# A change to a kernel

A Trainium2 kernel in raw Bass. Each change is traced through the code before it is run; then its result is given, and at the end why.

## The inputs

From the reference program:

~~~python
D_MODEL = 2048
BATCH = 1
SEQ = 256
DEPTH = 2
POOL_WIDTH = D_MODEL // 2
POOL_WINDOWS = (2, 4, 8, 16)
POOL_GROUP = POOL_WIDTH // len(POOL_WINDOWS)
HEAD_DIM = 128
N_HEADS = (D_MODEL - POOL_WIDTH) // HEAD_DIM
N_KV = 2
GROUP_SIZE = N_HEADS // N_KV
ATT_WIDTH = N_HEADS * HEAD_DIM
KV_WIDTH = N_KV * HEAD_DIM
CMP_LEN = 32
CMP_STRIDE = 16
SLC_LEN = 64
SLC_TOPK = 16
WIN = 512
Q_BLOCK = 128
SLC_Q_CHUNK = 32
D_FF = -(-8 * D_MODEL // (3 * 256)) * 256
IN_COLS = POOL_WIDTH + ATT_WIDTH + 6 * KV_WIDTH + 3 * N_HEADS
NORM_EPS = 1e-6
NEG_INF = -1e30
FORCE_BONUS = 1e3
kernel_name = "hymba_pool_nsa_alibi_adaln_block"
_drawn_inputs = setup_inputs
def setup_inputs(seed: int = 0) -> dict:
    key = jax.random.key(seed)
    ks = jax.random.split(key, 17)
    f32 = jnp.float32
    nrm = lambda k, shape, s: jax.random.normal(k, shape, f32) * s
    L = DEPTH
    return {
        "x": nrm(ks[0], (BATCH, SEQ, D_MODEL), 1.0),
        "c": nrm(ks[1], (BATCH, D_MODEL), 1.0),
        "w_ada": nrm(ks[2], (L, D_MODEL, 6 * D_MODEL), 0.5 * D_MODEL ** -0.5),
        "b_ada": nrm(ks[3], (L, 6 * D_MODEL), 0.02),
        "norm_g": 1.0 + nrm(ks[4], (L, 2, D_MODEL), 0.05),
        "w_in": nrm(ks[5], (L, D_MODEL, IN_COLS), D_MODEL ** -0.5),
        "q_gain": 1.0 + nrm(ks[6], (L, HEAD_DIM), 0.05),
        "k_gain": 1.0 + nrm(ks[7], (L, 3, HEAD_DIM), 0.05),
        "pe_cmp": nrm(ks[8], (L, 2, CMP_LEN, HEAD_DIM), 0.5),
        "w_cmp1": nrm(ks[9], (L, 2, CMP_LEN * HEAD_DIM, HEAD_DIM), (CMP_LEN * HEAD_DIM) ** -0.5),
        "w_cmp2": nrm(ks[10], (L, 2, HEAD_DIM, HEAD_DIM), HEAD_DIM ** -0.5),
        "w_pool": nrm(ks[11], (L, len(POOL_WINDOWS), POOL_GROUP, POOL_GROUP), POOL_GROUP ** -0.5),
        "pool_scale": 1.0 + nrm(ks[12], (L, POOL_WIDTH), 0.05),
        "w_out": nrm(ks[13], (L, D_MODEL, D_MODEL), D_MODEL ** -0.5),
        "w_gate_up": nrm(ks[14], (L, D_MODEL, 2 * D_FF), D_MODEL ** -0.5),
        "w_down": nrm(ks[15], (L, D_FF, D_MODEL), D_FF ** -0.5),
    }
def setup_inputs(seed=0):
    import zlib
    import numpy as np
    out = dict(_drawn_inputs(seed))
    spreads = {}
    factors = {'q_gain': 8.0, 'k_gain': 8.0, 'pool_scale': 4.175}
    for name, (base, spread) in spreads.items():
        noise = np.random.default_rng([zlib.crc32(name.encode()), seed]).standard_normal(out[name].shape)
        drawn = base * np.exp(spread * noise) if base else spread * noise
        out[name] = __import__('jax').numpy.asarray(drawn.astype(out[name].dtype))
    for name, factor in factors.items():
        out[name] = (out[name] * factor).astype(out[name].dtype)
    return out
~~~

## The kernel

This version passes the check below. Parts that the changes do not touch are left out, as marked.

~~~python
from collections import namedtuple
from contextlib import ExitStack
import numpy as np
import concourse.bass as bass
from concourse import mybir
ALU = mybir.AluOpType
ACT = mybir.ActivationFunctionType
F32 = mybir.dt.float32
F32R = mybir.dt.float32r
I32 = mybir.dt.int32
X = mybir.AxisListType.X
P = 128
D, T, DEPTH = 2048, 256, 2
TOKS = T // P
KT = D // P
POOL, HEADS, KV, DH = 1024, 8, 2, 128
# ... lines 17 to 19 left out
CMP_LEN, CMP_STRIDE = 32, 16
# ... lines 21 to 41 left out
TILES = T_MLP + PARTS * PART_TILES + LAST_TILES
# ... lines 43 to 77 left out
S_USE = ordered(
# ... lines 79 to 82 left out
M_USE = ordered(
# ... lines 84 to 86 left out
A_USE = ordered(
# ... lines 88 to 93 left out
B_USE = ordered(
# ... lines 95 to 156 left out
    last, out = {}, []
# ... lines 158 to 170 left out
        n, before = last.get(s, (0, None))
        out.append((s, n, before))
        last[s] = (n + 1, q)
# ... lines 174 to 189 left out
CV = {"pool_scale": 0, "q_gain": 8, "k_gain": 9, "pe": 12}
# ... lines 191 to 196 left out
K_OWN = K_FOLD + BLK
# ... lines 198 to 217 left out
def pool_matrices():
    out = np.zeros((P, len(POOL_WINDOWS), 3 * P), np.float32)
    t = np.arange(T)
    for i, w in enumerate(POOL_WINDOWS):
        count = np.minimum(t + 1, w)
        m = np.where((t[:, None] <= t[None, :]) & (t[:, None] > t[None, :] - w), 1.0 / count[None, :], 0.0)
        m = m - np.eye(T)
        out[:, i, :T] = m[:P]
        out[:, i, T:] = m[P:, P:]
# ... lines 227 to 237 left out
    def __init__(self, sem, per_layer, per_part=0, start=0):
        self.sem, self.per_layer, self.per_part, self.start = sem, per_layer, per_part, start
    def at(self, here, n):
        return here.value(n + self.start, self.per_layer, self.per_part)
class Bank:
    def __init__(self, tile, full, free):
        self.tile, self.full, self.free = tile, full, free
def build(nc, x_in, x_turned, stream, w_ada, vec, vec_all, c_row, const, gate_row, out):
    ctx = ExitStack()
    with ctx:
        def sb(name, shape, dt=F32):
            return ctx.enter_context(nc.sbuf_tensor(name, shape, dt))
        def count(name, per_layer=0, per_part=0, start=0):
            return Count(ctx.enter_context(nc.semaphore(name)), per_layer, per_part, start)
# ... lines 252 to 255 left out
        h_hi, h_lo = sb("h_hi", [P, KT, T], F32R), sb("h_lo", [P, KT, T], F32R)
        a_hi, a_lo = sb("a_hi", [P, PART_KT, T], F32R), sb("a_lo", [P, PART_KT, T], F32R)
# ... lines 258 to 261 left out
        mod = sb("mod", [P, 4, KT])
        half_sum, gate_col = sb("half_sum", [P, GROUP]), sb("gate_col", [P, KT])
        k_sb = sb("k_sb", [P, K_N])
        bufa = sb("bufa", [P, 2, 512])
        bufb = sb("bufb", [P, 2, 512])
        uc = sb("uc", [P, 1024])
        kT = sb("kT", [P, 2, KV, T])
# ... lines 269 to 271 left out
        pooledT = sb("pooledT", [P, 2, T])
# ... lines 273 to 295 left out
        ps = [ctx.enter_context(nc.psum_tensor(f"ps{b}", [P, 512], F32)) for b in range(8)]
# ... lines 297 to 299 left out
        bank_a = Bank(ps[5], count("a_full", a_uses, 3), count("a_free", a_uses, 3, 1))
        bank_b = Bank(ps[6], count("b_full", b_uses, 3), count("b_free", b_uses, 3, 1))
# ... lines 302 to 306 left out
        x_added, turned_landed = [count(f"x_added{n}") for n in range(4)], count("turned_landed")
        root_ready = count("root_ready", 1)
        squares_summed, first_staged, first_h = count("squares_summed"), count("first_staged"), count("first_h")
        cv_landed, nv_landed = count("cv_landed", 16), count("nv_landed")
        hi_ready = count("hi_ready", HALVES, PART_HALVES)
        lo_ready = count("lo_ready", HALVES, PART_HALVES)
        gemm_done = count("gemm_done", 2 * HALVES, 2 * PART_HALVES, 8)
        chunk_free = [count(f"chunk_free{b}", CHUNKS // 2, PART_CHUNKS // 2, 1) for b in range(4)]
# ... lines 315 to 321 stand in the diff
        squared = count("squared", 16, 0, 8)
        silu_done = count("silu_done", 12 * PARTS + 2 * LAST_UP, 12)
        ff_hi = count("ff_hi", 6 * PARTS + LAST_UP, 6)
        cond_ready = count("cond_ready")
        c_landed, ones_ready, c_spread = count("c_landed"), count("ones_ready"), count("c_spread")
        ada_summed = count("ada_summed")
        scale_ready = count("scale_ready")
# ... lines 329 to 334 left out
        dve_step = count("dve_step")
# ... lines 336 to 343 left out
        product = (bufa[:, 0], pooledT[:].rearrange("p k t -> p (k t)"))
# ... lines 345 to 356 left out
        def _(sp):
# ... lines 358 to 361 left out
            def load(n):
                s, cols = n % 4, tile_cols(n % TILES)
# ... lines 364 to 371 left out
                sp.dma_start(raw[s][:, 0:cols], flat[n, :, 0:cols]).then_inc(raw_landed[s].sem, 16)
# ... lines 373 to 402 left out
        def _(pool):
# ... lines 404 to 415 left out
            for layer in range(DEPTH):
                here.layer = layer
                for t in range(TILES):
                    if layer == 0 and t == T_U0:
                        pool.wait_ge(gemm_done.sem, gemm_done.start + 2 * UNSPLIT)
                        pool.wait_ge(h_ready.sem, 8)
# ... lines 422 to 425 left out
                    if layer == 0 and t == 45:
                        pool.wait_ge(bank_b.full.sem, bank_b.full.at(here, B_USE["heads 3"] + 1))
# ... lines 428 to 430 left out
                    if layer == 0 and t in X_AT:
                        n = X_AT.index(t)
                        cols = slice(n * 512, (n + 1) * 512)
                        pool.wait_ge(x_updated.sem, x_updated.at(here, 2 * n + 2))
                        pool.dma_start(x[:, :, cols], x_in.rearrange("(q p) d -> p q d", p=P)[:, :, cols],
                                       accum_op=ALU.add).then_inc(x_added[n].sem, 16)
# ... lines 437 to 440 left out
        def _(pe):
# ... lines 442 to 448 left out
            def window_chunk():
                return [(bank.tile, bank.free.sem, bank.free.at(here, uses["kv"]))
                        for bank, uses in ((bank_s, S_USE), (bank_m, M_USE))]
# ... lines 452 to 472 left out
            def tile(t, banks, rows, first, last, between=None, normed=None):
                passes = ((0, whi), (1, whi), (0, wlo)) if normed is None else ((0, whi), (0, wlo), (1, whi))
                for a in range(2):
                    if normed is not None:
                        pe.wait_ge(norm_hi.sem, norm_hi.at(here, normed + a + 1))
# ... lines 478 to 482 left out
                    for i, (low, w) in enumerate(passes):
                        if w is wlo:
                            pe.wait_ge(lo_ready.sem, lo_ready.at(here, half_of(t) + a + 1))
                        if low and normed is not None:
                            pe.wait_ge(h_ready.sem, h_ready.at(here, normed + a + 1))
# ... lines 488 to 510 left out
            def first_pair(which, t, chunks):
                meet, split = meeting(here.layer, which)[0], 8 * (which - 1)
                for tok in range(TOKS):
                    for i in range(2):
                        for a in range(2):
                            if tok == 0:
                                split_ready(t + i, a)
                            if i == 0:
# ... lines 519 to 521 left out
                                if tok == 0:
                                    pe.wait_ge(early_hi.sem, 2 * meet + a + 1)
                                else:
                                    pe.wait_ge(norm_hi.sem, norm_hi.at(here, split + a + 1))
                                s, cols = (half_of(t) + a) % 4, slice(tok * P, (tok + 1) * P)
# ... lines 527 to 533 left out
                                if tok == 0:
                                    pe.wait_ge(early_h.sem, 2 * meet + a + 1)
                                else:
                                    pe.wait_ge(h_ready.sem, h_ready.at(here, split + a + 1))
# ... lines 538 to 574 left out
            def norm_turn(which, j):
                bank, uses = (bank_a, A_USE) if j % 2 == 0 else (bank_b, B_USE)
                pe.wait_ge(bank.free.sem, bank.free.at(here, uses[f"norm{which} {j}"]))
# ... lines 578 to 590 left out
            def early_turn(layer, which, j):
                bank, uses = (bank_a, A_USE) if j == 0 else (bank_b, B_USE)
                meet, there = meeting(layer, which)[0], layer_of(layer)
                pe.wait_ge(bank.free.sem, bank.free.at(there, uses[f"norm{which} {j}"]))
                pe.wait_ge(early_staged.sem, 2 * meet + j + 1)
                turn_block(bank, j, 0).then_inc(early_turned.sem, 1)
# ... lines 597 to 600 left out
            def norm(which, t0, chunks):
# ... lines 602 to 623 left out
            def first_chunks(chunks):
# ... lines 625 to 643 left out
                pe.wait_ge(h_ready.sem, 8)
            def stage_turn(bank, use, st, tok, n, stage=None):
                stage = bufb[:, tok] if stage is None else stage
                pe.wait_ge(bank.free.sem, bank.free.at(here, use))
# ... lines 648 to 714 left out
            def kcmp_turn():
                pe.wait_ge(bank_a.free.sem, bank_a.free.at(here, A_USE["kcmp"]))
# ... lines 717 to 720 left out
            def cmp_scores(g):
                pe.wait_ge(bank_m.free.sem, bank_m.free.at(here, M_USE[f"cmp scores {g}"]))
                pe.wait_ge(bank_a.free.sem, bank_a.free.at(here, A_USE["kcmp"] + 1))
                pe.wait_ge(bank_a.free.sem, bank_a.free.at(here, A_USE[f"q {g}"] + 1))
                if g == 0:
                    pe.wait_ge(bank_b.free.sem, bank_b.free.at(here, B_USE["q 0"] + 1))
# ... lines 727 to 734 left out
            def scores(n):
                u, g, q, h, nk = step_of(n)
                pe.wait_ge(bank_s.free.sem, bank_s.free.at(here, S_USE[f"scores {n}"]))
                if n == 0:
                    pe.wait_ge(bank_a.free.sem, bank_a.free.at(here, A_USE["q 0"] + 1))
                    pe.wait_ge(bank_b.free.sem, bank_b.free.at(here, B_USE["q 0"] + 1))
                pe.matmul(bank_s.tile[:, 0:2 * nk], qT[:, q, h, :], kT[:, :, g, 0:nk], start=True,
                          stop=True).then_inc(bank_s.full.sem, 1)
            def probs_turn(n):
                u, g, q, h, nk = step_of(n)
                pe.wait_ge(bank_a.free.sem, bank_a.free.at(here, A_USE[f"probs {n}"]))
# ... lines 746 to 756 left out
            def head_out(n):
                u, g, q, h, nk = step_of(n)
                r = n % REP
                if r == 0:
                    pe.wait_ge(bank_b.free.sem, bank_b.free.at(here, B_USE[f"heads {u}"]))
                pe.wait_ge(bank_a.free.sem, bank_a.free.at(here, A_USE[f"probs {n}"] + 1))
# ... lines 763 to 769 left out
                if r == REP - 1:
                    pe.wait_ge(bank_s.free.sem, bank_s.free.at(here, S_USE[f"cmp probs {u}"] + 1))
                    pe.matmul(bank_b.tile[:], vcmp[:, g, :], pcT[:], start=False, stop=True)\
                        .then_inc(bank_b.full.sem, 1)
# ... lines 774 to 801 left out
            def mix(i):
                pe.wait_ge(bank_a.free.sem, bank_a.free.at(here, A_USE[f"mix {i}"]))
# ... lines 804 to 839 left out
            def mlp_part(o, ups, groups, last=False):
                t0, c0 = T_MLP + o * PART_TILES, C_MLP + o * PART_CHUNKS
                def use(k):
# ... lines 843 to 845 left out
                def turn(k):
                    pe.wait_ge(bank_of(k).free.sem, bank_of(k).free.at(here, use(k)))
# ... lines 848 to 850 left out
                    for i in range(2):
                        for tok in range(TOKS):
                            at = (i * TOKS + tok) * P
                            src = tok * 256 + i * P
# ... lines 855 to 864 left out
                for m in range(4 * ups, 4 * ups + (3 if last else 4) * groups):
                    n, g = divmod(m - 4 * ups, groups)
                    if n == 0:
                        for k in (2 * g, 2 * g + 1):
                            pe.wait_ge(bank_of(k).free.sem, bank_of(k).free.at(here, use(k) + 1))
# ... lines 870 to 873 left out
            pe.sem_inc(gemm_done.sem, 8)
            for b in range(4):
                pe.sem_inc(chunk_free[b].sem, 1)
            for bank in (bank_s, bank_m, bank_a, bank_b):
                pe.sem_inc(bank.free.sem, 1)
            pe.sem_inc(bank_b.full.sem, 4)
            pe.sem_inc(bank_b.free.sem, 4)
            for s in range(4):
                pe.sem_inc(raw_free[s].sem, T_Q0[0] // 4)
            pe.wait_ge(ones_ready.sem, 1)
            pe.wait_ge(c_landed.sem, 32)
            for i in range(4):
                pe.matmul(ps[i][:], pooledT[0:1, 0, 0:P], (bufa, bufb)[i // 2][0:1, i % 2, :], start=True, stop=True)\
# ... lines 887 to 889 left out
            for layer in range(DEPTH):
# ... lines 891 to 895 left out
                else:
                    norm(1, T_KV, chunks)
                for i, t in enumerate((*T_Q0, *T_Q1)):
                    if t == 24:
                        hidden_fold()
                        stage_turn(bank_a, A_USE["q 0"], ST_Q0, 0, 4)
                        stage_turn(bank_b, B_USE["q 0"], ST_Q0 + 1, 1, 4)
# ... lines 903 to 925 left out
                for n, tiles in enumerate(T_PASS1):
                    for i, t in enumerate(tiles):
                        attention_side(t)
                        if n == 0 and i == 0:
                            for j in (0, 1):
                                pe.wait_ge(bank_a.free.sem, bank_a.free.at(here, A_USE[f"mix {j}"] + 1))
                        if n == 0 and i == 1:
                            for u in (0, 1):
                                pe.wait_ge(bank_b.free.sem, bank_b.free.at(here, B_USE[f"heads {u}"] + 1))
                        tile(t, chunk(C_PASS1 + n), a_rows(2 * i), i == 0, i == 1, lambda t=t: middle(t))
                for n in range(3):
                    for i in range(2):
                        t = T_PASS2 + 2 * n + i
                        attention_side(t)
                        if n == 0 and i == 0:
                            for j in (2, 3):
                                pe.wait_ge(bank_a.free.sem, bank_a.free.at(here, A_USE[f"mix {j}"] + 1))
                        if n == 0 and i == 1:
                            for u in (2, 3):
                                pe.wait_ge(bank_b.free.sem, bank_b.free.at(here, B_USE[f"heads {u}"] + 1))
# ... lines 946 to 955 left out
        def _(act):
# ... lines 957 to 986 left out
            def copy_window():
                for tok, bank in enumerate((bank_s, bank_m)):
# ... lines 989 to 991 left out
                    act.sem_inc(bank.full.sem, 1)
# ... lines 993 to 995 left out
            def take(bank, use, dst, src, scale=1.0):
                act.wait_ge(bank.full.sem, bank.full.at(here, use + 1))
                act.activation(dst, src, ACT.Copy, scale=scale).then_inc(bank.free.sem, 1)
            def norm(which, t0):
                meet, old = meeting(here.layer, which)
                squares = 6 if which == 2 else 14
                updated = 14 if which == 2 else 16 + 8 * PARTS + 6
                bank_uses = ((bank_a, A_USE), (bank_b, B_USE))
# ... lines 1004 to 1007 left out
                def stage_block(j, tok):
                    return act.activation(bufb[:, j % 2, tok * 256:(tok + 1) * 256],
                                          x[:, tok, j * 256:(j + 1) * 256], ACT.Copy, scale=rs[:, tok:tok + 1])
                def stage(j):
                    stage_block(j, 0)
                    stage_block(j, 1).then_inc(norm_staged.sem, 1)
                def modulate(j, i, src, cols):
                    k = 2 * j + i
                    return act.activation(bufa[:, j % 2, i * T + cols.start:i * T + cols.stop],
# ... lines 1017 to 1022 stand in the diff
                square(squares, 3, 0, updated + 1, old)
                split_hi(t0, 0)
                split_hi(t0, 1)
                act.wait_ge(rs_of_block.sem, 2 * meet + 1)
                for j in range(2):
                    stage_block(j, 0).then_inc(early_staged.sem, 1)
# ... lines 1029 to 1038 stand in the diff
                act.wait_ge(rs_of_block.sem, 2 * meet + 2)
                for j in range(2):
                    stage_block(j, 1).then_inc(norm_staged.sem, 1)
                for j in range(8):
                    bank, uses = bank_uses[j % 2]
                    use = uses[f"norm{which} {j}"]
                    cols = slice(P, T) if j < 2 else slice(0, T)
                    if j % 2 == 0:
                        act.wait_ge(scale_ready.sem, mod_groups(here.layer, which, j))
                    if which == 2 and j == 2:
                        split_hi(t0 + 2, 0)
# ... lines 1050 to 1059 stand in the diff
                        split_hi(t0 + 2, 1)
                    for t in after.get(j, ()):
                        split_hi(t0 + t, 0)
                        split_hi(t0 + t, 1)
            def first_norm():
                act.wait_ge(turned_landed.sem, 16)
                for i in range(8):
                    if i >= 2:
# ... lines 1068 to 1070 left out
                for p in range(8):
                    act.wait_ge(first_staged.sem, p // 2 + 1)
                    act.wait_ge(scale_ready.sem, p + 1)
                    for k in (2 * p, 2 * p + 1):
                        act.activation(xT[:, k, :], xT[:, k, :], ACT.Identity, bias=mod[:, 0, k:k + 1],
                                       scale=mod[:, 1, k:k + 1]).then_inc(first_h.sem, 1)
                    act.wait_ge(first_h.sem, 2 * p + 2)
                    act.activation(h_hi[:, 2 * p:2 * p + 2, :].rearrange("p k t -> p (k t)"),
                                   xT[:, 2 * p:2 * p + 2, :].rearrange("p k t -> p (k t)"), ACT.Copy)\
                        .then_inc(norm_hi.sem, 1)
                act.sem_inc(norm_staged.sem, 8)
                act.sem_inc(hi_ready.sem, UNSPLIT)
# ... lines 1083 to 1088 left out
            def square(i, n, tok, updated, place=here):
                act.wait_ge(x_updated.sem, x_updated.at(place, updated))
                act.wait_ge(squared.sem, squared.at(place, i - 1))
                act.activation(h_hi[:, 8 + 2 * tok:10 + 2 * tok, :].rearrange("p k t -> p (k t)"),
                               x[:, tok, n * 512:(n + 1) * 512], ACT.Square,
                               accum_out=ssq[:, tok, n:n + 1]).then_inc(squared.sem, 1)
            def exp(n):
                u, g, q, h, nk = step_of(n)
                act.wait_ge(bank_s.free.sem, bank_s.free.at(here, S_USE[f"scores {n}"] + 1))
                for b in range(2):
                    row = bufa[:, n % 2, b * nk:(b + 1) * nk]
                    last = act.activation(row, row, ACT.Exp, scale=-1.0, bias=nmax[:, n % 2, b:b + 1],
                                          accum_out=sums[:, n % 2, b:b + 1])
                last.then_inc(exped.sem, 1)
            def weigh(n):
                nk = step_of(n)[4]
                act.wait_ge(fac_ready.sem, fac_ready.at(here, n + 1))
                for b in range(2):
                    row = bufa[:, n % 2, b * nk:(b + 1) * nk]
                    last = act.activation(row, row, ACT.Copy, scale=fac[:, n % 2, b:b + 1])
# ... lines 1109 to 1113 left out
            def heads_to_rows(u):
                g, q = u // TOKS, u % TOKS
                act.wait_ge(bank_b.full.sem, bank_b.full.at(here, B_USE[f"heads {u}"] + 1))
                dst = a_hi[:, 8:12, q * P:(q + 1) * P] if g == 0 else h_hi[:, 0:4, q * P:(q + 1) * P]
                act.activation(dst, bank_b.tile[:].rearrange("p (r t) -> p r t", r=REP), ACT.Copy)\
                    .then_inc(heads_hi.sem, 1)
            def mixed(i):
                act.wait_ge(bank_a.full.sem, bank_a.full.at(here, A_USE[f"mix {i}"] + 1))
                if i % 2 == 1:
                    act.sem_inc(raw_free[T_POOL[i // 2] % 4].sem, 1)
                for d in range(2):
                    k = 2 * i + d
                    last = act.activation(a_hi[:, k, :], bank_a.tile[:, d * T:(d + 1) * T], ACT.Copy,
                                          scale=cv[:, CV["pool_scale"] + k:CV["pool_scale"] + k + 1])
                last.then_inc(mix_hi.sem, 1)
            def period(t, nxt):
# ... lines 1130 to 1132 left out
                if t == 11:
                    copy_selected()
                    for tok, (bank, uses) in enumerate(((bank_a, A_USE), (bank_b, B_USE))):
                        take(bank, uses["kv 0"],
# ... lines 1137 to 1140 left out
                if t == 15:
                    act.wait_ge(bank_s.full.sem, bank_s.full.at(here, S_USE["logits"] + 1))
                    act.sem_inc(raw_free[T_GL % 4].sem, 1)
                    act.wait_ge(blocks_ready.sem, blocks_ready.at(here, 2))
                    act.activation(uc[:, 2 * P:4 * P], bank_s.tile[:, 0:T], ACT.Copy).then_inc(bank_s.free.sem, 1)
                    act.wait_ge(cv_landed.sem, cv_landed.at(here, 16))
                    take_keys(0)
                if t == 17:
                    act.wait_ge(bank_s.full.sem, bank_s.full.at(here, S_USE["gates turned"] + 1))
                    act.activation(gates[:].rearrange("p q h b -> p q (h b)"),
                                   bank_s.tile[:, 0:TOKS * BLK].rearrange("p (q n) -> p q n", q=TOKS)[:, :, 0:24],
                                   ACT.Exp, scale=-1.0).then_inc(bank_s.free.sem, 1)
                    take_keys(1)
                if t == 20:
                    copy_chunk(T_Q0[3], C_Q, lambda tok: bufb[:, tok, :],
                               lambda tok: qT[:, tok, 4:8].rearrange("p h t -> p (h t)"))
                    if here.layer == 0:
                        act.sem_inc(raw_free[T_Q0[3] % 4].sem, 1)
                if t == 22:
                    act.wait_ge(bank_m.full.sem, bank_m.full.at(here, M_USE["hidden"] + 1))
                    act.sem_inc(raw_free[T_CMP1[3] % 4].sem, 1)
                    take(bank_m, M_USE["hidden"], uc[:, 0:2 * P], bank_m.tile[:, 0:2 * P])
                if t == 24:
                    act.wait_ge(bank_m.full.sem, bank_m.full.at(here, M_USE["hidden turned"] + 1))
                    act.activation(hid[:].rearrange("p i n -> p (i n)"), bank_m.tile[:, 0:2 * BLK], ACT.Exp, scale=-1.0)\
                        .then_inc(hid_exp.sem, 1)
                    take_queries(0, ((bank_a, A_USE), (bank_b, B_USE)))
                if t == 27:
                    take(bank_a, A_USE["kcmp"], kcT[:, :, 0:NC],
                         bank_a.tile[:, 0:KV * P].rearrange("p (g c) -> p g c", g=KV)[:, :, 0:NC],
                         cv[:, CV["k_gain"]:CV["k_gain"] + 1])
                if t == 26:
                    copy_chunk(25, C_Q + 1, lambda tok: bufb[:, tok, :], lambda tok: uc[:, tok * 512:(tok + 1) * 512])
                    if here.layer == 0:
                        act.sem_inc(raw_free[T_Q1[3] % 4].sem, 1)
                if 1 <= m <= NSTEP:
                    n = m - 1
                    nk = step_of(n)[4]
                    take(bank_a, A_USE[f"probs {n}"], pT[:, n % 2, 0:2 * nk], bank_a.tile[:, 0:2 * nk])
# ... lines 1180 to 1199 left out
                if t == 28:
                    take_queries(1, ((bank_a, A_USE), (bank_s, S_USE)))
# ... lines 1202 to 1225 left out
            def take_cmp():
                act.wait_ge(bank_m.full.sem, bank_m.full.at(here, M_USE["cmp out"] + 1))
                act.sem_inc(raw_free[T_CMP2 % 4].sem, 1)
# ... lines 1229 to 1235 left out
            def take_cmp_probs(u):
                act.wait_ge(bank_s.full.sem, bank_s.full.at(here, S_USE[f"cmp probs {u}"] + 1))
                for r in range(REP):
                    last = act.activation(pcT[:, r * P:(r + 1) * P], bank_s.tile[:, 0:P], ACT.Copy,
                                          scale=k_sb[:, K_OWN + r:K_OWN + r + 1])
# ... lines 1241 to 1250 left out
            def mlp_part(o, ups, groups, last):
# ... lines 1252 to 1264 left out
                def rows(k):
                    bank, base = (bank_a, A_MLP) if k % 2 == 0 else (bank_b, B_MLP)
# ... lines 1267 to 1285 left out
            for i, part in enumerate((bufa, bufb)):
# ... lines 1287 to 1291 left out
            for layer in range(DEPTH):
# ... lines 1293 to 1295 left out
                else:
                    norm(1, 0)
# ... lines 1298 to 1300 left out
                norm(2, T_MLP)
# ... lines 1302 to 1308 left out
        def _(dve):
            here = Place()
            steps = [0]
            def step():
                steps[0] += 1
                return steps[0]
# ... lines 1315 to 1321 left out
            def ada_sums(halves):
                for q in halves:
# ... lines 1324 to 1333 left out
                    else:
                        which = (SH1, SC1, SH2, SC2).index(vec)
                        whole = mod[:, which, f:f + 1]
# ... lines 1337 to 1343 left out
                    dve.tensor_tensor_reduce(ada_buf[s], ada_buf[s], cond[:, a * ADA_K:(a + 1) * ADA_K], 1.0, start,
                                             ALU.mult, ALU.add, total).then_inc(ada_summed.sem, 1)
# ... lines 1346 to 1348 left out
                    if vec in (SC1, SC2):
                        b = NV_GAIN + (layer * 2 + (vec == SC2)) * KT + first
                        cols = mod[:, which, first:f + 1]
                        dve.wait_ge(ada_summed.sem, q + 1)
                        dve.scalar_tensor_tensor(cols, cols, 1.0, nv[:, b:b + g.n], ALU.add, ALU.mult)\
                            .then_inc(scale_ready.sem, 1)
            def rstd(v, width, done=None):
# ... lines 1356 to 1360 left out
                dve.tensor_scalar(v, v, 1.0 / width, EPS, ALU.mult, ALU.add).then_inc(dve_step.sem, 1)
                dve.wait_ge(dve_step.sem, step())
                inverse_root(v, y, e, done)
            def inverse_root(v, y, e, done):
                def then(i):
                    i.then_inc(dve_step.sem, 1)
                    dve.wait_ge(dve_step.sem, step())
                then(dve.tensor_scalar(y.bitcast(I32), v.bitcast(I32), -0.5, float(0x5f1ffff9), ALU.mult, ALU.add))
                then(dve.tensor_tensor(e, y, y, ALU.mult))
                then(dve.scalar_tensor_tensor(e, e, -0.375 * 0.703952253, v, ALU.mult, ALU.mult))
                then(dve.scalar_tensor_tensor(y, e, 0.375 * 0.703952253 * 2.38924456, y, ALU.add, ALU.mult))
                then(dve.tensor_tensor(e, y, y, ALU.mult))
                then(dve.scalar_tensor_tensor(e, e, 64.0 / 9.0, v, ALU.mult, ALU.mult))
                then(dve.scalar_tensor_tensor(e, e, -10.0 / 3.0, e, ALU.add, ALU.mult))
                last = dve.scalar_tensor_tensor(v, e, 5.0, y, ALU.add, ALU.mult)
# ... lines 1376 to 1379 left out
            def last_times(tok, t, c, place):
# ... lines 1381 to 1384 left out
                dve.tensor_tensor(product[tok], ps[b][:], gate[:, 1536:2048], ALU.mult)\
                    .then_inc(chunk_free[b].sem, 1)
            def last_plus(tok, c, place):
# ... lines 1388 to 1392 left out
                dve.tensor_tensor(xs, xs, product[tok], ALU.add).then_inc(x_updated.sem, 1)
            def norm(which, t0):
                meet, old = meeting(here.layer, which)
# ... lines 1396 to 1401 left out
                    after = {1: (2,), 2: (3,), 3: (4, 5), 4: (6,), 5: (7, 8), 6: (9,), 7: (10,)}
                def root_of(tok):
                    dve.wait_ge(squared.sem, squared.at(old, squares + tok + 1))
                    dve.scalar_tensor_tensor(rs[:, tok:tok + 1], ssq[:, tok, 3:4], 1.0 / D, part_mean[:, tok:tok + 1],
                                             ALU.mult, ALU.add).then_inc(dve_step.sem, 1)
                    dve.wait_ge(dve_step.sem, step())
                    inverse_root(rs[:, tok:tok + 1], root[:, tok:tok + 1], root_err[:, tok:tok + 1], rs_of_block)
                def low(j, cols):
# ... lines 1410 to 1417 stand in the diff
                dve.wait_ge(squared.sem, squared.at(old, squares))
                dve.tensor_reduce(part_mean, ssq[:, :, 0:3], X, ALU.add).then_inc(dve_step.sem, 1)
                dve.wait_ge(dve_step.sem, step())
                dve.tensor_scalar(part_mean, part_mean, 1.0 / D, EPS, ALU.mult, ALU.add).then_inc(dve_step.sem, 1)
                dve.wait_ge(dve_step.sem, step())
                root_of(0)
                split_lo(t0, 0)
                split_lo(t0, 1)
                early_low(0)
                last_times(1, t, c, old)
                early_low(1)
                last_plus(1, c, old)
                split_lo(t0 + 1, 0)
                root_of(1)
                split_lo(t0 + 1, 1)
                for j in range(8):
# ... lines 1434 to 1439 stand in the diff
                    for n in after.get(j, ()):
                        split_lo(t0 + n, 0)
                        split_lo(t0 + n, 1)
                        if which == 1 and n < 10:
                            ada_sums(ADA_SUMS.get((here.layer, t0 + n), ()))
                    if which == 2 and j < 7:
                        ada_sums(ADA_SUMS.get((here.layer, t0 + j), ()))
            def first_norm():
                def staged(g):
                    four = xT[:, 4 * g:4 * g + 4, :]
                    dve.tensor_tensor(four, four, root_row.unsqueeze(1).to_broadcast([P, 4, T]), ALU.mult)\
                        .then_inc(first_staged.sem, 1)
                def low(p):
                    dve.wait_ge(norm_hi.sem, p + 1)
                    pair = slice(2 * p, 2 * p + 2)
                    dve.tensor_tensor(h_lo[:, pair, :].rearrange("p k t -> p (k t)"),
                                      xT[:, pair, :].rearrange("p k t -> p (k t)"),
                                      h_hi[:, pair, :].rearrange("p k t -> p (k t)").bitcast(F32), ALU.subtract)\
                        .then_inc(h_ready.sem, 1)
                root_row, guess, err = bufa[:, 0, 0:T], bufa[:, 0, T:2 * T], bufa[:, 1, 0:T]
                ada_sums(range(4))
                dve.wait_ge(bank_a.full.sem, 4)
                dve.tensor_scalar(root_row, bank_a.tile[:, 0:T], 1.0 / D, EPS, ALU.mult, ALU.add)\
# ... lines 1463 to 1468 left out
                for p in range(1, 8):
# ... lines 1470 to 1473 left out
                    low(p - 1)
                low(7)
                dve.sem_inc(lo_ready.sem, UNSPLIT)
            def scale_heads(by, tok, rows, n):
                heads = rows.rearrange("p (n d) -> p n d", n=n)
                part = rows.shape[0]
                dve.tensor_tensor(heads, heads, by[0:part, tok, 0:n].unsqueeze(2).to_broadcast([part, n, DH]),
                                  ALU.mult).then_inc(stage_ready.sem, 1)
# ... lines 1482 to 1492 left out
            def steepen(g):
                by = k_sb[:, K_UP + REP * g:K_UP + REP * (g + 1)].unsqueeze(1).to_broadcast([P, TOKS, REP])
                if g == 1:
                    dve.tensor_tensor(ss[:], ss[:], by, ALU.mult).then_inc(root_ready.sem, 1)
                    return
                dve.tensor_tensor(ss[:], ss[:], by, ALU.mult).then_inc(dve_step.sem, 1)
                dve.wait_ge(dve_step.sem, step())
# ... lines 1500 to 1502 left out
            def blocks(i):
                if i == 0:
                    dve.wait_ge(bank_a.free.sem, bank_a.free.at(here, A_USE["kv 0"] + 1))
                    dve.wait_ge(bank_b.free.sem, bank_b.free.at(here, B_USE["kv 0"] + 1))
                src = uc[:, i * 512:(i + 1) * 512].rearrange("p (g c s) -> p g c s", g=KV, s=CMP_STRIDE)
                blk = (bufa, pT)[i][:].rearrange("p a b -> p (a b)")
                dve.memset(blk[:, KV * NC * CMP_LEN:BLK * CMP_LEN], 0.0)
                dst = blk[:, 0:KV * NC * CMP_LEN].rearrange("p (g c s) -> p g c s", g=KV, s=CMP_LEN)
                for a in range(2):
                    o = CV["pe"] + i * CMP_LEN + a * CMP_STRIDE
                    pe_cols = cv[:, o:o + CMP_STRIDE].unsqueeze(1).to_broadcast([P, NC, CMP_STRIDE])
                    for g in range(KV):
                        last = dve.tensor_tensor(dst[:, g, :, a * CMP_STRIDE:(a + 1) * CMP_STRIDE],
                                                 src[:, g, a:a + NC, :], pe_cols, ALU.add)
                last.then_inc(blocks_ready.sem, 1)
            def sigmoid_gates():
                dve.wait_ge(bank_s.free.sem, bank_s.free.at(here, S_USE["gates turned"] + 1))
                rows = gates[:].rearrange("p q h b -> p q (h b)")
                dve.tensor_scalar(rows, rows, 1.0, None, ALU.add).then_inc(dve_step.sem, 1)
                dve.wait_ge(dve_step.sem, step())
                dve.reciprocal(rows, rows).then_inc(dve_step.sem, 1)
                dve.wait_ge(dve_step.sem, step())
            def silu_hidden():
                rows = hid[:].rearrange("p i n -> p (i n)")
                dve.wait_ge(hid_exp.sem, hid_exp.at(here, 1))
                dve.tensor_scalar(rows, rows, 1.0, None, ALU.add).then_inc(dve_step.sem, 1)
                dve.wait_ge(dve_step.sem, step())
                dve.reciprocal(rows, rows).then_inc(dve_step.sem, 1)
                dve.wait_ge(dve_step.sem, step())
                for i in range(2):
                    both = [r.rearrange("p (g c) -> p g c", g=KV).unsqueeze(2).to_broadcast([P, KV, REP, NC])
                            for r in (bank_m.tile[:, i * BLK:i * BLK + KV * NC], hid[:, i, 0:KV * NC])]
                    last = dve.tensor_tensor(hid_wide[:, i].rearrange("p (g r c) -> p g r c", g=KV, r=REP),
                                             both[0], both[1], ALU.mult)
# ... lines 1537 to 1542 left out
            def cmp_bias(g):
                use = M_USE[f"cmp scores {g}"]
# ... lines 1545 to 1547 left out
                dve.wait_ge(bank_m.full.sem, bank_m.full.at(here, use + 1))
                dve.tensor_tensor(scored, bank_m.tile[:, 0:n].rearrange("p (q r c) -> p q r c", q=TOKS, r=REP),
                                  far.unsqueeze(2).to_broadcast([P, TOKS, REP, NC]), ALU.add)\
                    .then_inc(bank_m.free.sem, 1)
                dve.wait_ge(bank_m.free.sem, bank_m.free.at(here, use + 1))
                slopes = k_sb[:, K_DOWN + REP * g:K_DOWN + REP * (g + 1)]
                dve.tensor_tensor(scored, scored, slopes.unsqueeze(1).unsqueeze(3).to_broadcast([P, TOKS, REP, NC]),
                                  ALU.mult).then_inc(dve_step.sem, 1)
                dve.wait_ge(dve_step.sem, step())
                dve.tensor_reduce(m8[:], pc[g], X, ALU.max, negate=True).then_inc(dve_step.sem, 1)
                dve.wait_ge(dve_step.sem, step())
                dve.tensor_tensor(pc[g], pc[g], m8[:].unsqueeze(2).to_broadcast([P, 8, NC]), ALU.add)\
                    .then_inc(cmp_biased.sem, 1)
            def cmp_scale(g):
                dve.wait_ge(cmp_exped.sem, cmp_exped.at(here, g + 1))
                dve.tensor_reduce(f8[:], pc[g], X, ALU.add).then_inc(dve_step.sem, 1)
                dve.wait_ge(dve_step.sem, step())
                dve.reciprocal(f8[:], f8[:]).then_inc(dve_step.sem, 1)
                dve.wait_ge(dve_step.sem, step())
                f8v = f8[:].rearrange("p (q r) -> p q r", q=TOKS)
                dve.tensor_tensor(f8v, f8v, gates[:, :, REP * g:REP * (g + 1), 0], ALU.mult)\
                    .then_inc(dve_step.sem, 1)
                dve.wait_ge(dve_step.sem, step())
                dve.tensor_scalar(f8[:, 0:REP], f8[:, 0:REP], k_sb[:, K_SEEN:K_SEEN + 1], None, ALU.mult)\
                    .then_inc(dve_step.sem, 1)
                dve.wait_ge(dve_step.sem, step())
                dve.tensor_tensor(pc[g], pc[g], f8[:].unsqueeze(2).to_broadcast([P, 8, NC]), ALU.mult)\
                    .then_inc(cmp_ready.sem, 1)
            def bias(n):
                u, g, q, h, nk = step_of(n)
                use = S_USE[f"scores {n}"]
                if n >= 2:
                    dve.wait_ge(bank_a.full.sem, bank_a.full.at(here, A_USE[f"probs {n - 2}"] + 1))
                dve.wait_ge(bank_s.full.sem, bank_s.full.at(here, use + 1))
# ... lines 1582 to 1587 left out
            def scale(n):
# ... lines 1589 to 1592 left out
                dve.reciprocal(fac[:, n % 2], sums[:, n % 2, :]).then_inc(dve_step.sem, 1)
                dve.wait_ge(dve_step.sem, step())
                dve.tensor_tensor(fac[:, n % 2], fac[:, n % 2], gates[:, q, h, 1:3], ALU.mult)\
                    .then_inc(fac_ready.sem, 1)
            def heads_to_rows(u):
# ... lines 1598 to 1601 left out
                dve.tensor_tensor(lo[:, r0:r0 + 4, q * P:(q + 1) * P],
                                  bank_b.tile[:].rearrange("p (r t) -> p r t", r=REP),
                                  hi[:, r0:r0 + 4, q * P:(q + 1) * P].bitcast(F32), ALU.subtract)\
                    .then_inc(bank_b.free.sem, 1)
# ... lines 1606 to 1614 left out
            def into_x(m, t, c, n, buf):
                if m in (0, 8):
                    dve.wait_ge(gate_landed.sem, 16 * (2 * here.layer + (m == 8) + 1))
                if here.layer == 0 and m < 4:
                    if m % 2 == 0:
                        dve.wait_ge(ada_summed.sem, X_FREE[m // 2])
                    for tok in range(TOKS):
                        b = chunk_bank(c, tok)
                        dve.wait_ge(gemm_done.sem, gemm_done.at(here, 2 * half_of(t) + 2 + tok + 1))
                        dve.tensor_tensor(x[:, tok, n * 512:(n + 1) * 512], ps[b][:], gate[:, n * 512:(n + 1) * 512],
                                          ALU.mult).then_inc(chunk_free[b].sem, 1)
# ... lines 1626 to 1628 left out
                    dve.sem_inc(x_updated.sem, 2)
# ... lines 1630 to 1637 left out
                for tok in range(TOKS):
# ... lines 1639 to 1643 left out
                    dve.tensor_tensor(xs, xs, buf[:, tok, :], ALU.add).then_inc(x_updated.sem, 1)
# ... lines 1645 to 1699 left out
            def mlp_part(o, ups, groups, last):
                t0, c0 = T_MLP + o * PART_TILES, C_MLP + o * PART_CHUNKS
                tiles = 4 * (ups + groups)
                def times_up(k):
# ... lines 1704 to 1706 left out
                    for tok in range(TOKS):
                        dve.wait_ge(silu_done.sem, silu_done.at(here, 12 * o + 2 * k + tok + 1))
                        b = chunk_bank(c0 + k, tok)
                        dve.tensor_tensor(bufb[:, k % 2, tok * 256:(tok + 1) * 256],
                                          bufa[:, k % 2, tok * 256:(tok + 1) * 256], ps[b][:, 256:512],
                                          ALU.mult).then_inc(chunk_free[b].sem, 1)
# ... lines 1713 to 1800 left out
        for cols in pairs:
# ... lines 1802 to 1837 left out
~~~

## The check

Each version is built for the chip and then run in the instruction-level simulator with its race detector on. The run must end, and the outputs must be finite and agree with the reference within bounds. A version can fail by a data race, a semaphore race, a deadlock, NaN or inf, wrong values, a read of memory that it has not written, or a refusal by the build. The simulator fills memory that was never written with NaN and refuses most reads of bytes that still belong to an earlier tile. The race detector takes semaphore waits and drains, with what follows from them, as order. Queue order serves between TensorE's matmuls and transposes, except in the row-tile case below; on another engine it does not order a compute instruction's write after an earlier compute instruction's read, whatever the distance. It also counts as data races, when nothing orders them, two engines on one PSUM bank and 32-partition quadrant, reads included; two matmuls from different row tiles of one tiling mode into one bank and quadrant; and two Pool instructions in which different Q7 cores both read or both write the same 16 partitions, the cores being counted from each operand's start partition. A wait on an engine's compute instruction covers its earlier compute instructions. Most reads of SBUF or PSUM bytes last written under another tensor's name are refused, padding included.

## Change 1, to the kernel above

~~~diff
--- before.py
+++ after.py
@@ -315,7 +315,7 @@
         stage_ready = count("stage_ready", STAGES)
         rs_ready, norm_staged = count("rs_ready"), count("norm_staged", 16)
         rs_of_block = count("rs_of_block")
-        early_staged, early_turned, early_scaled = count("early_staged"), count("early_turned"), count("early_scaled")
+        early_staged, early_turned = count("early_staged"), count("early_turned")
         early_hi, early_h = count("early_hi"), count("early_h")
         norm_hi, h_ready = count("norm_hi", 16), count("h_ready", 16)
         x_updated = count("x_updated", 16 + 8 * PARTS + 8, 8)
@@ -1017,6 +1017,11 @@
                                           src[:, i * T + cols.start:i * T + cols.stop],
                                           ACT.Identity, bias=mod[:, 2 * which - 2, k:k + 1],
                                           scale=mod[:, 2 * which - 1, k:k + 1])
+                def scaled_high(j, i, src, cols):
+                    k = 2 * j + i
+                    return act.activation(h_hi[:, k, cols], src[:, i * T + cols.start:i * T + cols.stop],
+                                          ACT.Identity, bias=mod[:, 2 * which - 2, k:k + 1],
+                                          scale=mod[:, 2 * which - 1, k:k + 1])
                 def high(j, cols):
                     return act.activation(h_hi[:, 2 * j:2 * j + 2, cols],
                                           bufa[:, j % 2, :].rearrange("p (k t) -> p k t", k=2)[:, :, cols], ACT.Copy)
@@ -1029,10 +1034,8 @@
                 act.wait_ge(scale_ready.sem, mod_groups(here.layer, which, 0))
                 for j in range(2):
                     act.wait_ge(early_turned.sem, 2 * meet + j + 1)
-                    modulate(j, 0, bank_uses[j][0].tile, slice(0, P))
-                    modulate(j, 1, bank_uses[j][0].tile, slice(0, P)).then_inc(early_scaled.sem, 1)
-                    act.wait_ge(early_scaled.sem, 2 * meet + j + 1)
-                    high(j, slice(0, P)).then_inc(early_hi.sem, 1)
+                    scaled_high(j, 0, bank_uses[j][0].tile, slice(0, P))
+                    scaled_high(j, 1, bank_uses[j][0].tile, slice(0, P)).then_inc(early_hi.sem, 1)
                 split_hi(t0 + 1, 0)
                 square(squares + 1, 3, 1, updated + 2, old)
                 split_hi(t0 + 1, 1)
@@ -1050,10 +1053,14 @@
                     if j >= 2:
                         act.wait_ge(h_ready.sem, h_ready.at(here, 8 * (which - 1) + j - 1))
                     act.wait_ge(bank.full.sem, bank.full.at(here, use + 1))
-                    modulate(j, 0, bank.tile, cols)
-                    modulate(j, 1, bank.tile, cols).then_inc(bank.free.sem, 1)
-                    act.wait_ge(bank.free.sem, bank.free.at(here, use + 1))
-                    high(j, cols).then_inc(norm_hi.sem, 1)
+                    if j < 2:
+                        scaled_high(j, 0, bank.tile, cols)
+                        scaled_high(j, 1, bank.tile, cols).then_inc(norm_hi.sem, 1)
+                    else:
+                        modulate(j, 0, bank.tile, cols)
+                        modulate(j, 1, bank.tile, cols).then_inc(bank.free.sem, 1)
+                        act.wait_ge(bank.free.sem, bank.free.at(here, use + 1))
+                        high(j, cols).then_inc(norm_hi.sem, 1)
                     if j + 2 < 8:
                         stage(j + 2)
                     if which == 2 and j == 2:
@@ -1410,8 +1417,17 @@
                     return dve.tensor_tensor(h_lo[:, 2 * j:2 * j + 2, cols],
                                              bufa[:, j % 2, :].rearrange("p (k t) -> p k t", k=2)[:, :, cols],
                                              h_hi[:, 2 * j:2 * j + 2, cols].bitcast(F32), ALU.subtract)
+                def modulate(j, cols):
+                    src = (bank_a, bank_b)[j].tile
+                    for i in range(2):
+                        k, at = 2 * j + i, slice(i * T + cols.start, i * T + cols.stop)
+                        last = dve.tensor_scalar(bufa[:, j, at], src[:, at], mod[:, 2 * which - 1, k:k + 1],
+                                                 mod[:, 2 * which - 2, k:k + 1], ALU.mult, ALU.add)
+                    last.then_inc(dve_step.sem, 1)
+                    dve.wait_ge(dve_step.sem, step())
                 def early_low(j):
                     dve.wait_ge(early_hi.sem, 2 * meet + j + 1)
+                    modulate(j, slice(0, P))
                     low(j, slice(0, P)).then_inc(early_h.sem, 1)
                 last_times(0, t, c, old)
                 last_plus(0, c, old)
@@ -1434,6 +1450,9 @@
                     if which == 2 and j == 2:
                         split_lo(t0 + 2, 0)
                     dve.wait_ge(norm_hi.sem, norm_hi.at(here, 8 * (which - 1) + j + 1))
+                    if j < 2:
+                        modulate(j, slice(P, T))
+                        dve.sem_inc((bank_a, bank_b)[j].free.sem, 1)
                     low(j, slice(P, T) if j < 2 else slice(0, T)).then_inc(h_ready.sem, 1)
                     if which == 2 and j == 2:
                         split_lo(t0 + 2, 1)
~~~

### Trace

1. The hunks, in order.
- Hunk 1: drops the semaphore `early_scaled`.
- Hunk 2: adds ScalarE `scaled_high(j, i, src, cols)`: PSUM bank to `h_hi[:, k, cols]`, with `mod` as bias and scale.
- Hunk 3: early part, j = 0, 1, columns 0:128: two `scaled_high` replace `modulate`, the `early_scaled` wait and `high`; increments `early_hi`.
- Hunk 4: main ScalarE loop: for j < 2, two `scaled_high` increment `norm_hi`; the `bank.free` increment and the wait on it go. j >= 2 is unchanged.
- Hunk 5: adds VectorE `modulate(j, cols)`: reads `bank_a`/`bank_b` (ps5, ps6) and `mod`, writes `bufa[:, j, at]`, uses `dve_step`; called in `early_low`.
- Hunk 6: VectorE main loop, j < 2: `modulate(j, slice(P, T))`, then `dve.sem_inc` on that bank's `free`.

2. Indices and values. T = 256, so `at` is 0:128 and 256:384 in the early part, 128:256 and 384:512 in the main part, inside the 512 columns of the bank and of `bufa[:, j]`; k = 0..3. These are the columns that `low` reads through `rearrange("p (k t) -> p k t", k=2)[:, :, cols]`. `mult` by `mod[:, 2*which-1]`, then `add` of `mod[:, 2*which-2]`, matches ScalarE's scale and bias. `h_lo` is `bufa` minus `h_hi`, so hi plus lo still equals the fp32 value in `bufa`; a last-bit difference between the engines lands in `h_lo`.

3. Operands. An activation from PSUM into the F32R tile `h_hi` has the same operand kinds as `heads_to_rows`, and the Trainium skill, "PSUM — Partial Sum Buffer", lets ScalarE and VectorE read PSUM, with at most one tensor input from PSUM per VectorE instruction. The new `tensor_scalar` has one; its two pointer scalars are both fp32 from `mod`, and all operands start at partition 0. Nothing here is illegal.

4. Two engines on one bank, early part. The same page says two engines on one bank and quadrant collide, reads included. ScalarE reads bank j, and the second read increments `early_hi` to `2*meet+j+1`. VectorE reads bank j after `dve.wait_ge(early_hi.sem, 2 * meet + j + 1)`, which also carries `early_turned`. For j = 0 VectorE is on ps5 while ScalarE may be on ps6: different banks. Closed by the `early_hi` wait.

5. Is `mod` ready for VectorE? ScalarE waits `scale_ready >= mod_groups(here.layer, which, 0)` before `scaled_high`, which read the same columns k, and VectorE waits on the increment that follows. The order is inherited.

6. VectorE's early read of the bank against TensorE's next write of it (`late_turn(which, j)`, token block 1). Before the change ScalarE's reads were covered through `norm_staged`, incremented later on ScalarE. Now VectorE reads too. `modulate` ends with a `dve_step` wait; `root_of(1)` comes later on VectorE and `inverse_root(..., rs_of_block)` increments `rs_of_block` to `2*meet+2`. ScalarE waits `act.wait_ge(rs_of_block.sem, 2 * meet + 2)` before `stage_block(j, 1).then_inc(norm_staged.sem, 1)`. The body of `late_turn` (lines 597 to 600) is left out; the turn needs that staged block as input, so the chain runs VectorE read, `rs_of_block`, `norm_staged`, TensorE write. ScalarE's main read follows `bank.full`, later still. The chain holds.

7. VectorE's early write of `bufa` against earlier users. `product[0]` is `bufa[:, 0]`: `last_plus(0)` reads it on VectorE and increments `x_updated`. ScalarE's `square(squares, 3, 0, updated + 1, old)` waits for that value before the early `scaled_high`, and `early_hi` brings it back to VectorE. Besides, the `dve_step` waits after `part_mean` cover every earlier VectorE instruction. Earlier ScalarE accesses to `bufa` are covered by `early_hi`. `last_times(1)` writes `product[1]`, which is `pooledT`, not `bufa[:, 1]`. No unordered pair.

8. `h_hi` writes by `scaled_high`. The old path wrote `h_hi[:, 2j:2j+2, cols]` after waits on `early_turned` or `bank.full` and then on ScalarE's own semaphore. The cross-engine waits stay. Question: did the self-waits order anything else? `early_scaled` covered earlier ScalarE instructions before the `h_hi` write: `square` writes rows 8:12, `stage_block` writes `bufb`; neither touches rows 0:4. An earlier ScalarE write to rows 0:4 (`heads_to_rows`, g = 1) lies behind `square`'s wait on `squared >= i - 1`, a later ScalarE instruction. The self-waits served the `bufa` read in `high`, which is gone for j < 2.

9. Main part, j = 0 and 1. ScalarE waits `bank.full >= use+1`, reads the bank, raises `norm_hi` to `8*(which-1)+j+1`. VectorE waits for that value, reads the bank, waits `dve_step`, then does `sem_inc` on `free`. The PSUM page warns that an increment on a sequencer instruction is no completion signal; here the `dve_step` wait, hung on the last read, stands in front of it, so both engines' reads are complete. `free` still gains one per use, so `A_USE` and `B_USE` counts agree. `low` reads `bufa` after the same wait.

10. j = 2, first trip on the old path. TensorE waits `bank_a.free` for `uses["norm{which} 2"]`, now met by VectorE's increment. VectorE needs only `norm_hi` for j = 0, which ScalarE gives without waiting on VectorE's j = 0. ScalarE then waits `h_ready >= 8*(which-1)+1`, that is `low(0)`, before writing `bufa[:, 0]` whole; this covers the early `low(0)` and VectorE's writes as well. For j = 3 it is `low(1)` and `bufa[:, 1]`; j = 7 waits `+6`, unchanged. TensorE's `first_pair` waits on `early_h` and `h_ready` for blocks that do not depend on j = 2. For `which == 2`, `split_lo(t0 + 2, 0)` comes at j = 2, after both increments. No cycle appears.

11. Semaphore order on `bank.free`. Increments now alternate between engines: VectorE for j = 0, ScalarE for j = 2. ScalarE's increment follows `bank.full` for use j = 2, which follows TensorE's wait met by VectorE's increment. The previous increment precedes `early_turn`'s wait on `free`. ScalarE's wait `free >= use+1` at j = 2 can be met only by its own increment, as the next use waits for it. `dve_step`: each `modulate` pairs one increment with one `step()` and waits at once, so the count stays in line.

12. `stage(j + 2)` overwrites `bufb[:, j % 2]`, which TensorE's turn j read. The `bank.full` wait for that turn still precedes it on ScalarE. Closed by `act.wait_ge(bank.full.sem, bank.full.at(here, use + 1))`.

13. Weighing. No fault is found in the printed lines. The riskiest new access is VectorE's early read of ps5/ps6 against TensorE's second turn into the same bank; it is closed by `act.wait_ge(rs_of_block.sem, 2 * meet + 2)` ahead of the `norm_staged` increment. Next is the bare `sem_inc` on `free`, closed by the `dve_step` wait in `modulate`. The forecast is that this version passes; the residual risk is a race through the lines left out.

Verdict before the run: it passes the check (chance of passing: 80 in 100).

### Result

The version passed the check. It also gave the right result on a Trainium2 chip.

## Why change 1 passed

A near version failed with a data race:

~~~text
PsumBankConflict: PSUM bank conflict (core 0): Activation READ(ps5) and the earlier DVE READ(ps5) both use PSUM bank 5, partitions 0-31, and nothing orders them: the earlier instruction is DVE instruction #619 and engine Activation is only synchronized with DVE instructions through #615.
[cut]
~~~

From that version to this one:

~~~diff
--- before.py
+++ after.py
@@ -1427,7 +1427,6 @@
                     dve.wait_ge(dve_step.sem, step())
                 def early_low(j):
-                    dve.wait_ge(early_turned.sem, 2 * meet + j + 1)
+                    dve.wait_ge(early_hi.sem, 2 * meet + j + 1)
                     modulate(j, slice(0, P))
-                    dve.wait_ge(early_hi.sem, 2 * meet + j + 1)
                     low(j, slice(0, P)).then_inc(early_h.sem, 1)
                 last_times(0, t, c, old)
@@ -1451,14 +1450,9 @@
                     if which == 2 and j == 2:
                         split_lo(t0 + 2, 0)
+                    dve.wait_ge(norm_hi.sem, norm_hi.at(here, 8 * (which - 1) + j + 1))
                     if j < 2:
-                        bank, uses = ((bank_a, A_USE), (bank_b, B_USE))[j]
-                        dve.wait_ge(bank.full.sem, bank.full.at(here, uses[f"norm{which} {j}"] + 1))
                         modulate(j, slice(P, T))
-                        dve.wait_ge(norm_hi.sem, norm_hi.at(here, 8 * (which - 1) + j + 1))
-                        dve.sem_inc(bank.free.sem, 1)
-                        low(j, slice(P, T)).then_inc(h_ready.sem, 1)
-                    else:
-                        dve.wait_ge(norm_hi.sem, norm_hi.at(here, 8 * (which - 1) + j + 1))
-                        low(j, slice(0, T)).then_inc(h_ready.sem, 1)
+                        dve.sem_inc((bank_a, bank_b)[j].free.sem, 1)
+                    low(j, slice(P, T) if j < 2 else slice(0, T)).then_inc(h_ready.sem, 1)
                     if which == 2 and j == 2:
                         split_lo(t0 + 2, 1)
~~~

The change adds a second reader, VectorE's `modulate`, to ps5 and ps6, which ScalarE's `scaled_high` also reads. The Trainium skill, "PSUM — Partial Sum Buffer", states the deciding rule: two engines on one bank and 32-partition quadrant collide even when both only read.

Two waits keep the readers apart. In `early_low`, `dve.wait_ge(early_hi.sem, 2 * meet + j + 1)` stands before `modulate(j, slice(0, P))`. In the main loop the wait on `norm_hi` stands before `modulate(j, slice(P, T))`. Each increment hangs on the second `scaled_high`, so both ScalarE reads have finished. After the main loop's reads, TensorE's next write into the bank follows `free`, raised behind the `dve_step` wait that ends `modulate`. After the early reads `free` is not raised: the second turn, `late_turn`, is held by the `rs_of_block` and `norm_staged` chain of step 6.

The near version waited only on `early_turned` and `bank.full` before `modulate`. ScalarE waits on the same TensorE signals, so both engines were released together, and the waits on `early_hi` and `norm_hi` came after the read. The message fits: "Activation READ(ps5) and the earlier DVE READ(ps5)", with ScalarE synchronized through #615 while the read is #619. ps5 is `bank_a`, so j = 0. The message does not name the loop; the early pair is likely, as it comes first. The main loop has the same gap; moving only one wait was not run. Message and skill page agree.

The trace in hindsight. Steps 4 and 9 decided it: they named the read-against-read bank rule and closed it with the `early_hi` and `norm_hi` waits, the lines the near version had after `modulate`. Step 13 ranked VectorE's early read against TensorE's second turn as the riskiest access, while the near failure shows that a two-reader pair, that of step 4 or of step 9, was the live one. Step 6 rested on the left-out body of `late_turn`, step 7 on the partly left-out `last_plus`, step 11 on left-out use tables. The race detector's pass settles those doubts for the check; the chip run gave the right result.

To carry over. When part of a PSUM evacuation moves to a second engine so that ScalarE and VectorE both read one bank and quadrant, check that the second reader's read is ordered after the first reader's by waits or drains, for instance by a wait on the first reader's increment, and not only by a wait on TensorE's signal for the write that both read. Check too that the bank's release comes after both reads complete.
